# A change to a kernel

A Trainium2 kernel in raw Bass. Each change is traced through the code before it is run; then its result is given, and at the end why.

## The inputs

From the reference program:

~~~python
D_MODEL = 1024
BATCH = 1
SEQ = 512
DEPTH = 1
CHUNK = 64
Q_BLOCK = 128
ROPE_THETA = 500000.0
EPS = 1e-6
NEG = -1e30
MLA_HEADS = 8
MLA_Q_LORA = 384
MLA_KV_LORA = 256
MLA_NOPE = 64
MLA_ROPE = 32
MLA_V = 64
DSA_HEADS = 8
DSA_HEAD_DIM = 64
DSA_ROT = DSA_HEAD_DIM // 4
IDX_HEADS = 8
IDX_DIM = 64
IDX_ROT = IDX_DIM // 4
DSA_TOPK_MAX = 256
N_GROUPS = 8
EXPERTS_PER_GROUP = 4
N_EXPERTS = N_GROUPS * EXPERTS_PER_GROUP
EXPERT_FF = 256
TOPK_IN_GROUP = 2
IN_SIZES = (
    MLA_Q_LORA,
    MLA_KV_LORA,
    MLA_ROPE,
    DSA_HEADS * DSA_HEAD_DIM,
    DSA_HEADS * DSA_HEAD_DIM,
    DSA_HEADS * DSA_HEAD_DIM,
    IDX_HEADS * IDX_DIM,
    IDX_DIM,
    IDX_HEADS,
    D_MODEL,
    D_MODEL,
)
IN_WIDTH = sum(IN_SIZES)
N_META = 16
CONV_WIDTH = D_MODEL
CONV_KERNEL = 31
RWKV_HEAD = 64
RWKV_HEADS = D_MODEL // RWKV_HEAD
RWKV_WIDTH = RWKV_HEADS * RWKV_HEAD
DECAY_LORA = 64
ICLR_LORA = 64
GATE_LORA = 160
D_FF = 2816
FFN_KERNEL = 3
ALPHA = (2.0 * DEPTH) ** 0.25
def setup_inputs(seed=0):
    out = dict(first_inputs(seed))
    for name, value in second_inputs(seed + 1).items():
        if name != "x":
            out[name + "_2"] = value
    return out
def setup_inputs(seed=0):
    import zlib
    import numpy as np
    out = dict(_drawn_inputs(seed))
    spreads = {}
    factors = {'mla_q_norm_g': 2.944, 'b_router_group': 2.857, 'b_router_expert': 3.609}
    for name, (base, spread) in spreads.items():
        noise = np.random.default_rng([zlib.crc32(name.encode()), seed]).standard_normal(out[name].shape)
        drawn = base * np.exp(spread * noise) if base else spread * noise
        out[name] = __import__('jax').numpy.asarray(drawn.astype(out[name].dtype))
    for name, factor in factors.items():
        out[name] = (out[name] * factor).astype(out[name].dtype)
    return out
~~~

## The kernel

This version passes the check below. Parts that the changes do not touch are left out, as marked.

~~~python
from contextlib import ExitStack
import numpy as np
import concourse.bass as bass
from concourse import mybir
F32 = mybir.dt.float32
F32R = mybir.dt.float32r
ALU = mybir.AluOpType
ACT = mybir.ActivationFunctionType
AX = mybir.AxisListType.X
P = 128
D = 1024
KD = D // P
T1 = 512
# ... lines 14 to 24 left out
N_EXP, FF = 32, 256
# ... lines 26 to 28 left out
NF = D_FF // P
ALPHA = 2.0 ** 0.25
RH = 16
CH = 64
# ... lines 33 to 207 left out
def program(nc, x_t, slabs, moe_slabs, params_d, router_bias, const0, const1, const2, out):
    top = ExitStack()
    with top:
        count = [0]
        first_sems = []
        def sem(name, first=None):
            count[0] += 1
            if first is None:
                return top.enter_context(nc.semaphore(name))
            first_sems.append(nc.alloc_semaphore(name=name))
            return first_sems[-1]
        def sbt(ctx, name, shape, dt=F32):
            return ctx.enter_context(nc.sbuf_tensor(name, shape, dt))
        def block():
            return nc.Block(no_gpsimd_drain=True)
        h_d = nc.dram_tensor("h_spill", [P, KD, T2], F32, kind="Internal").ap()
# ... lines 224 to 226 left out
        acc = [top.enter_context(nc.psum_tensor(f"acc{j}", [P, 2, 512], F32)) for j in range(4)]
# ... lines 228 to 233 left out
        def link(e, eng, ins):
            c = chains[e]
            c[1] += 1
            ins.then_inc(c[0], 1)
            eng.wait_ge(c[0], c[1])
        def k0(name, n=P, at=0):
            return c0[:, C0[name] + at:C0[name] + at + n]
# ... lines 241 to 251 left out
        def load_slabs(sp, name=None):
# ... lines 253 to 379 left out
        def normalize(tag, src, dst, kt, t, mean, gain, bias=None, eps=EPS_RMS, func=None, sent=None):
# ... lines 381 to 386 left out
            with ExitStack() as ctx:
# ... lines 388 to 390 left out
                with block() as b:
# ... lines 392 to 406 left out
                    def _(act):
# ... lines 408 to 415 left out
                        nc.scalar.activation(fold(std[:, :], t), A(1, t), ACT.Sqrt,
                                             bias=k0("eps", 1, eps)).then_inc(rooted, 1)
                        if centre:
                            for k in range(kt):
                                wait(act, scaled, k + 1)
                                ins = nc.scalar.activation(dst(k), dst(k), func or ACT.Identity, scale=gain(k),
                                                           bias=bias(k))
                                if sent:
                                    ins.then_inc(sent[0], 1)
# ... lines 425 to 451 left out
        def first_block(xt):
            with ExitStack() as c1x:
# ... lines 454 to 457 left out
                with block() as b:
                    @b.sync
                    def _(sp):
                        sp.dma_start(xt[:, :, :], x_t).then_inc(loaded, 16)
# ... lines 462 to 475 left out
        def enter_second(xt, h, c2):
# ... lines 477 to 479 left out
            with ExitStack() as ex, block() as b:
# ... lines 481 to 511 left out
                def _(act):
                    act.wait_ge(scaled, 1)
                    for k in range(KD):
                        nc.scalar.activation(h[:, k, META:T2], xt[:, k, :], ACT.Copy, scale=pcol("final_norm_g", k)).then_inc(scaled, 1)
                    for k in range(4):
                        nc.scalar.activation(sqx[k][:, :], xt[:, k, :], ACT.Square).then_inc(x_sq, 1)
                    for k in range(KD):
# ... lines 519 to 522 left out
                        if k < 4:
                            act.wait_ge(x_summed, k + 1)
                            nc.scalar.activation(sqx[k][:, :], xt[:, k + 4, :], ACT.Square).then_inc(x_sq, 1)
# ... lines 526 to 531 left out
                def _(dve):
                    tt = nc.vector.tensor_tensor
                    dve.wait_ge(meaned, 1)
                    for k in range(KD):
                        tt(fold(h[:, k, :], T2), fold(h[:, k, :], T2), A(0, T2), ALU.subtract).then_inc(centred, 1)
# ... lines 537 to 540 left out
                    tt(fold(root[:, :], T2), A(1, T2), fold(ease[:, :], T2), ALU.add).then_inc(under, 1)
# ... lines 542 to 544 left out
                    for k in range(KD):
                        tt(h[:, k, :], h[:, k, :], root[:, :], ALU.mult).then_inc(normed, 1)
        def attention_part(att, xt, h, k1):
# ... lines 548 to 551 left out
            gb = sbt(att, "gb", [P, KD, T1])
# ... lines 553 to 576 left out
            with ExitStack() as px:
# ... lines 578 to 584 left out
                with block() as b:
                    sq = lambda i: gb[:, i % 4, :]
                    std = lambda i: gb[:, 4 + i, :]
                    prod = [gb[:, 6, :], gb[:, 7, :]]
# ... lines 589 to 627 left out
                    def _(act):
                        w.begin(act, ["c_q"], hx)
                        def root(j, n):
                            act.wait_ge(c_summed, n)
                            nc.scalar.activation(std(j), acc[2 + j][:, 1, :], ACT.Sqrt, bias=k0("eps", 1, EPS_RMS)).then_inc(c_root, 1)
# ... lines 633 to 670 left out
                logit_ready, logit_out, rel_used = sem("logit_ready", True), sem("logit_out", True), sem("rel_used", True)
                g_ready, g_out = sem("gates_ready", True), sem("gates_out", True)
# ... lines 673 to 683 stand in the diff
                            for u in which:
                                qt, hd = units[u]
                                nk, r0 = (qt + 1) * P, 64 * (hd % 2)
                                if u >= 4:
# ... lines 688 to 694 stand in the diff
                    @b.scalar
                    def _(act):
                        def relus(which):
# ... lines 698 to 714 stand in the diff
                        for u, (qt, hd) in enumerate(units):
                            nk, s = (qt + 1) * P, sel[qt]
# ... lines 717 to 726 stand in the diff
                                continue
                            dve.wait_ge(rel_used, u + 1)
                            link("dve", dve, nc.vector.memset(s[0:64, nk - 64:nk], NEG))
# ... lines 730 to 795 left out
            with ExitStack() as px, block() as b:
# ... lines 797 to 809 left out
                def _(dve):
                    ax.dve(dve)
                    bx.dve(dve)
                    for i in range(16):
                        dve.wait_ge(oy_ready, i + 1)
                        d, g = (h, ga) if i < 8 else (gb, gb)
# ... lines 816 to 818 left out
                def _(pool):
                    w.all_pool(pool, ["w_o_a", "w_o_b"])
                    for i in range(8):
                        pool.wait_ge(oy_out, 9 + i)
                        link("pool", pool, nc.gpsimd.tensor_tensor(h[:, i, :], h[:, i, :], gb[:, i, :], ALU.add))
# ... lines 824 to 826 left out
        def out_projection(xt, h):
            xo_ready, xo_out = sem("xo_ready", True), sem("xo_out", True)
            with ExitStack() as px, block() as b:
# ... lines 830 to 840 left out
                def _(dve):
                    yx.dve(dve)
                    for i in range(8):
                        dve.wait_ge(xo_ready, i + 1)
                        nc.vector.tensor_tensor(xt[:, i, :], xt[:, i, :], acc[i % 4][:, 0, :],
# ... lines 846 to 853 left out
        def attend(kinds):
# ... lines 855 to 858 left out
            with ExitStack() as ax, block() as b:
# ... lines 860 to 868 left out
                def _(pe):
# ... lines 870 to 876 left out
                    def turn(p):
                        for h_ in two:
                            pe.wait_ge(scaled, 2 * p + h_ + 1)
                            if p >= 1:
                                pe.wait_ge(pt_out, 2 * p + h_ - 1)
                            for kt in range(pairs[p][1] + 1):
                                mm = nc.tensor.transpose(acc[2][:, h_, kt * P:(kt + 1) * P],
                                                         sc[p % 2][h_][:, kt * P:(kt + 1) * P], k0("ident"))
                            mm.then_inc(pt_ready, 1)
# ... lines 886 to 955 left out
        def route(h, k1, h_tok, comb, rank, passes):
# ... lines 957 to 959 left out
            with ExitStack() as rx, block() as b:
# ... lines 961 to 980 left out
                def _(pe):
# ... lines 982 to 987 left out
                    for i in range(8):
# ... lines 989 to 991 left out
                        for q in range(4):
                            mm = nc.tensor.transpose(acc[i % 4][:, 1, q * P:(q + 1) * P],
                                                     h[:, 4 * half + q, tok * P:(tok + 1) * P], k0("ident"))
# ... lines 995 to 998 left out
                            nc.tensor.matmul(acc[0][:, 0, 8 * tok:8 * tok + 8], k1("before" if t == tok else "ones"),
                                             hot[:, t, :], start=(t == 0), stop=(t == tok))
# ... lines 1001 to 1004 left out
                def _(dve):
                    v = nc.vector
                    L = lambda ins: link("dve", dve, ins)
# ... lines 1008 to 1013 left out
                    def first_best(x, top, n, rev, tmp, best, signal=None):
# ... lines 1015 to 1018 left out
                        ins = v.tensor_tensor(best, tmp, bc(9, n), ALU.is_equal)
                        if signal is None:
                            L(ins)
                        else:
                            ins.then_inc(signal, 1)
# ... lines 1024 to 1071 left out
        def experts(mx, xt, h, k1):
# ... lines 1073 to 1082 left out
            unused_found, fetched, x_turned, put_back = sem("unused_found", True), sem("rows_fetched", True), sem("rows_turned", True), sem("rows_back", True)
            g_hi, g_lo, c_copied, y_out = sem("g_hi", True), sem("g_lo", True), sem("c_copied", True), sem("y_out", True)
            silued, hid_made, hid_turned = sem("silued", True), sem("hid_made", True), sem("hid_turned", True)
# ... lines 1086 to 1091 stand in the diff
                whi = [sbt(ex, f"moe_whi{j}", [P, 1024], F32R) for j in range(AHEAD)]
                wlo = [sbt(ex, f"moe_wlo{j}", [P, 1024], F32R) for j in range(AHEAD)]
# ... lines 1094 to 1099 left out
                sl, hid = [[sbt(ex, f"{n}{i}", [P, FF]) for i in range(2)] for n in ("silu", "hid")]
                hidt = [[sbt(ex, f"hid_t{i}_{n}", [P, FF], F32R) for n in ("hi", "lo")] for i in range(2)]
# ... lines 1102 to 1132 left out
                def _(pe):
# ... lines 1134 to 1139 left out
                    def turn_rows(n):
                        pe.wait_ge(fetched, n * 16 + 16)
                        for k in range(KD):
                            mm = nc.tensor.transpose(bank(5 + k // 4)[:, k % 4 * P:k % 4 * P + P], rows[:, k * P:(k + 1) * P], k0("ident"))
                            if k % 4 == 3:
                                mm.then_inc(x_turned, 1)
                    def body(n, g):
# ... lines 1147 to 1149 left out
                        def gate_up(e):
                            if e >= 2:
                                pe.wait_ge(hid_made, n * 4 + e - 1)
                            for i in range(4):
# ... lines 1154 to 1157 left out
                                        mm = mmul(bank(e % 2), x[:, k * P:(k + 1) * P], w[:, q * 512:q * 512 + 512],
                                                  start=(k == 0 and m == 0), stop=(k == KD - 1 and m == 2))
# ... lines 1160 to 1169 stand in the diff
                                pe.wait_ge(y_out, n * 2 + 2)
                            pe.wait_ge(hid_lo, n * 4 + e + 1)
                            for f in range(2):
                                hi, lo = slab(number["down", e, f])
                                x_hi_, x_lo_ = hidt[e % 2]
# ... lines 1175 to 1181 left out
                        pe.wait_ge(c_copied, n + 1)
                        list_slots(n + 1, bass.ds(g + 1, 1))
                        gate_up(1)
                        turn(0)
# ... lines 1186 to 1194 stand in the diff
                        down(3)
                    list_slots(0, slice(0, 1))
# ... lines 1197 to 1199 left out
                def _(act):
                    cp_ = lambda d, s_: nc.scalar.activation(d, s_, ACT.Copy)
                    def slots(n):
                        for i in range(2):
                            act.wait_ge(x_turned, n * 2 + i + 1)
                            cp_(hg[0][:, 512 * i:512 * i + 512], bank(5 + i)).then_inc(g_hi, 1)
                    def weights(n):
                        act.wait_ge(listed, n + 1)
                        act.wait_ge(index_made, n + 1)
                        cp_(cs[:, :], bank(7)[:, 0:4]).then_inc(c_copied, 1)
                    def body(n, g):
# ... lines 1211 to 1213 left out
                        def silu(e):
                            act.wait_ge(w_used, n * PER + number["gate_up", e, 3] + 1)
                            if e >= 2:
                                act.wait_ge(hid_made, n * 4 + e - 1)
# ... lines 1218 to 1224 stand in the diff
                        silu(1)
                        turn(0)
                        rounds(8, 12)
# ... lines 1228 to 1237 stand in the diff
                        act.wait_ge(hid_made, n * 4 + 4)
                        weights(n + 1)
                        act.wait_ge(w_used, n * PER + PER)
                        act.wait_ge(y_free, n + 1)
                        for i in range(2):
                            cp_(ys[:, i * 512:i * 512 + 512], bank(2 + i)).then_inc(y_out, 1)
# ... lines 1244 to 1251 left out
                def _(dve):
                    tt = nc.vector.tensor_tensor
                    def make_onehot(group):
                        for t in range(4):
                            ins = nc.vector.tensor_scalar(gm[:, t, :], k1("iota"), rank[:, t, group], None, ALU.is_equal)
                        ins.then_inc(onehot, 1)
# ... lines 1258 to 1264 left out
                    def slots(n):
                        for i in range(2):
                            dve.wait_ge(g_hi, n * 2 + i + 1)
                            at = slice(512 * i, 512 * i + 512)
                            tt(hg[1][:, at], bank(5 + i), hg[0][:, at].bitcast(F32), ALU.subtract).then_inc(g_lo, 1)
                    def body(n, g):
                        def rests(lo, hi):
                            for u in range(lo, hi):
                                rest_slab(dve, tt, n, u + AHEAD)
                        def hidden(e):
# ... lines 1275 to 1279 left out
                            nc.vector.scalar_tensor_tensor(out=hid[e % 2][:, :], in0=sl[e % 2][:, :], scalar=cs[:, e:e + 1],
                                                           in1=bank(e % 2)[:, FF:2 * FF], op0=ALU.mult,
# ... lines 1282 to 1288 stand in the diff
                        dve.wait_ge(index_kept, n + 1)
                        indices(n + 1)
                        make_onehot(bass.ds(g + 2, 1))
                        rests(4, 8)
                        hidden(1)
                        turn(0)
                        rests(8, 12)
# ... lines 1296 to 1305 stand in the diff
                    def next_pass(ps):
                        for half in range(2):
# ... lines 1308 to 1314 left out
                    for u in range(AHEAD):
                        rest_slab(dve, tt, 0, u)
# ... lines 1317 to 1340 left out
            with ExitStack() as ex, block() as b:
# ... lines 1342 to 1350 left out
                def _(pe):
                    for t in range(4):
                        pe.wait_ge(came[t], 16)
                    for k in range(KD):
                        if k >= 4:
                            pe.wait_ge(m_added, k - 3)
                        for t in range(4):
                            mm = nc.tensor.transpose(bank(k % 4)[:, t * P:(t + 1) * P], mt[t][:, k * P:(k + 1) * P], k0("ident"))
                        mm.then_inc(m_turned, 1)
                @b.vector
                def _(dve):
                    for k in range(KD):
                        dve.wait_ge(m_turned, k + 1)
                        nc.vector.tensor_tensor(xt[:, k, :], xt[:, k, :], bank(k % 4), ALU.add).then_inc(m_added, 1)
        def second_block(h, c2):
            def k2(name, n=CH, at=0):
                return c2[:, C2[name] + at:C2[name] + at + n]
            with ExitStack() as rx:
                mixers(rx, h, k2)
            ffn(h)
        def mixers(rx, h, k2):
            spilled = sem("spilled")
            wa, xg = sbt(rx, "wa", [P, T2]), sbt(rx, "xg", [P, 2, T2])
            r, k, v = (sbt(rx, n, [P, KD, T2]) for n in ("rw_r", "rw_k", "rw_v"))
            with ExitStack() as cx:
# ... lines 1376 to 1381 left out
                with ExitStack() as gx, block() as b:
                    sg = [sbt(gx, f"glu_sg{i}", [P, T2]) for i in range(2)]
# ... lines 1384 to 1417 left out
                rw_dest = ([r[:, i, :] for i in range(8)] + [k[:, i, :] for i in range(8)]
                           + [v[:, i, :] for i in range(8)] + [wa[:, :]] + [xg[:, i, :] for i in range(2)])
# ... lines 1420 to 1422 left out
                with ExitStack() as tx, block() as b:
# ... lines 1424 to 1456 left out
                    def _(dve):
# ... lines 1458 to 1460 left out
                        def conv(n):
# ... lines 1462 to 1465 left out
                            if j == 0:
                                ins = nc.vector.tensor_scalar(csum(q), x, tap(q, 0), par[:, o_b + q:o_b + q + 1], ALU.mult, ALU.add)
                            else:
                                d = fold(cv[:, q, :], T2) if j == TAPS - 1 else csum(q)
                                ins = nc.vector.scalar_tensor_tensor(out=d, in0=x, scalar=tap(q, j), in1=csum(q),
                                                                     op0=ALU.mult, op1=ALU.add)
                            ins.then_inc(tapped, 1)
# ... lines 1473 to 1492 left out
                normalize("lnconv", lambda q: cv[:, q, :], lambda q: cv[:, q, :], KD, T2, k0("mean1024"),
                          lambda q: pcol("conv_ln_g", q), lambda q: pcol("conv_ln_b", q), EPS_LN, ACT.Silu)
                ya_out, ya_done = sem("ya_out"), sem("ya_done")
                with ExitStack() as px, block() as b:
# ... lines 1497 to 1517 left out
                    def _(sp):
                        load_slabs(sp, "conv_out")
                        sp.dma_start(h_d, h[:, :, :]).then_inc(spilled, 16)
# ... lines 1521 to 1523 left out
            with ExitStack() as wx:
                a, wc = sbt(wx, "rw_a", [P, KD, T2]), sbt(wx, "rw_wc", [P, KD, 8])
                kk = h
# ... lines 1527 to 1533 stand in the diff
            sq_made, sq_used, rooted, bounded, inverted, owned = (sem("kk_" + n) for n in ("sq", "summed", "root", "bounded", "inverted", "owned"))
            spread, kk_made, scr_made, key_made, scanned = (sem("kk_" + n) for n in ("spread", "made", "scr", "key", "scanned"))
# ... lines 1536 to 1538 left out
            with ExitStack() as nx, block() as b:
# ... lines 1540 to 1547 left out
                of_heads = lambda i: k2("heads", 16, 16 * i)
# ... lines 1549 to 1605 left out
                def _(dve):
                    tt = nc.vector.tensor_tensor
# ... lines 1608 to 1613 left out
                    for i in range(8):
# ... lines 1615 to 1618 left out
                        nc.vector.tensor_tensor_scan(lw[:, i, :], k2("resets", T2), lw[:, i, :], 0.0, ALU.mult,
# ... lines 1620 to 1622 left out
                        tt(k[:, i, :], k[:, i, :], scr[:, i, :], ALU.mult).then_inc(key_made, 1)
                    for i in range(8):
# ... lines 1625 to 1628 left out
                        tt(r[:, i, :], r[:, i, :], e[:, :], ALU.mult)
# ... lines 1630 to 1636 left out
                def _(pool):
                    tt = nc.gpsimd.tensor_tensor
                    nc.gpsimd.tensor_copy(own[:, :, :], k0("ident")[0:16, 0:16].unsqueeze(2).to_broadcast([16, 16, 64])).then_inc(owned, 1)
                    for i in range(8):
                        pool.wait_ge(kk_made, i + 1)
                        pool.wait_ge(scr_made, i + 1)
                        tt(a[:, i, :], a[:, i, :], kk[:, i, :], ALU.mult).then_inc(b_made, 1)
                    for i in range(8):
                        pool.wait_ge(e_dn, i + 1)
                        pool.wait_ge(key_made, i + 1)
                        tt(k[:, i, :], k[:, i, :], ed[i % 2][:, :], ALU.mult)
                        pool.wait_ge(b_made, i + 1)
                        tt(a[:, i, :], a[:, i, :], ed[i % 2][:, :], ALU.mult).then_inc(dn_used, 1)
# ... lines 1650 to 1653 left out
        def recurrence(r, k, v, kk, a, o, wc, k2):
# ... lines 1655 to 1658 left out
            X_, M_, MT_, BACK = 0, 2, 4, 6
# ... lines 1660 to 1663 left out
            def counts():
# ... lines 1665 to 1672 left out
                def back(ti, i):
# ... lines 1674 to 1734 left out
            def did(ins, who, *key):
                sent[who] += 1
                assert plan[who][key] == sent[who], (who, key)
                ins.then_inc(sems[who], 1)
            chunk0 = lambda ti: 2 * ti
            with ExitStack() as nx, block() as b:
# ... lines 1741 to 1751 left out
                def _(pe):
# ... lines 1753 to 1866 left out
                    def back(ti, i):
# ... lines 1868 to 1874 left out
                    def tail(ti):
                        t0, n, chunks, nl = tiles[ti]
                        def turn(w, g, out_bank):
                            for q in range(4):
                                mm = nc.tensor.transpose(bank(out_bank)[0:n, q * P:(q + 1) * P],
                                                         arrays[w][:, 4 * g + q, t0:t0 + n], k0("ident"))
                            did(mm, "pe", ti, "tm", w, g)
# ... lines 1882 to 1943 left out
                    for i in range(N_PIECES):
                        back(NT - 1, i)
                @b.scalar
                def _(act):
                    cp_ = lambda d, s_: nc.scalar.activation(d, s_, ACT.Copy)
                    def front(ti):
                        for u in two:
# ... lines 1951 to 1953 left out
                            did(cp_(at[u][:, :, :], eight(bank(X_ + u))), "act", ti, "at", u)
                    def back(ti, i):
# ... lines 1956 to 1961 left out
                        did(cp_(o[:, :, t], eight(bank(BACK + 1))[:, :, 0:cn]), "act", ti, "ys", j_)
                    def tail(ti):
                        n = tiles[ti][1]
                        def turned(w, from_bank):
                            after(act, "pe", ti, "tm", w, 0)
                            did(cp_(tm[w][0:n, 0:512], bank(from_bank)[0:n, :]), "act", ti, "tm", w, 0)
                        turned(TM_V, BACK)
                        turned(TM_A, X_)
                        for u in two:
                            after(act, "pe", ti, "z", u)
                            did(cp_(z[u][:, :, :], eight(bank(M_ + u))), "act", ti, "z", u)
                        turned(TM_B, BACK)
                        turned(TM_K, X_)
                        for u in two:
                            after(act, "pe", ti, "u0", u)
                            did(cp_(uv[u][:, :, :], eight(bank(M_ + u))), "act", ti, "u0", u)
                        for c in range(len(tiles[ti][2])):
                            after(act, "pe", ti, "g", c)
                            did(cp_(gt[c][:, :, :], eight(bank(MT_ + c))), "act", ti, "g", c)
                    front(0)
                    for ti in range(NT):
                        nl = tiles[ti][3]
                        for l in range(1, nl):
                            for u in two:
                                after(act, "pe", ti, "x", u, l)
                                did(cp_(X[u][:, :, :], eight(bank(X_ + u))), "act", ti, "x", u, l)
                            if ti:
                                back(ti - 1, l - 1)
                        if ti:
                            for i in range(nl - 1, N_PIECES):
                                back(ti - 1, i)
# ... lines 1993 to 1995 left out
                    for i in range(N_PIECES):
                        back(NT - 1, i)
                @b.vector
                def _(dve):
                    tt = nc.vector.tensor_tensor
                    def front(ti):
                        for u in two:
                            after(dve, "pe", ti, "m0", u)
                            link("dve", dve, tt(M[u][:, :, :], eight(bank(M_ + u)), mask("level0_low"), ALU.mult))
                            did(tt(M[u][:, :, :], M[u][:, :, :], mask("eye"), ALU.add), "dve", ti, "m0", u)
                        for u in two:
                            after(dve, "pe", ti, "mt0", u)
                            did(tt(MT[u][:, :, :], eight(bank(MT_ + u)), mask("levels"), ALU.mult), "dve", ti, "mt0", u)
                    def back(ti, i):
                        name, j_ = piece_of(ti, i)
                        if name == "u":
# ... lines 2012 to 2014 left out
                            for u in two:
                                ins = tt(uv[u][rows, :, :], uv[u][rows, :, :], eight(bank(BACK + u)[rows, :]), ALU.add)
                            did(ins, "dve", ti, "u", j_)
                        elif name == "s" and ti < NT - 1:
# ... lines 2019 to 2021 left out
                            link("dve", dve, tt(sn[:, :, :], s[:, :, :], eight(bank(BACK)), ALU.add))
                            did(tt(sn[:, :, :], sn[:, :, :], wc[:, :, cg:cg + 1].to_broadcast([P, 8, 64]), ALU.mult),
                                "dve", ti, "s", j_)
                            after(dve, "dve", ti, "s", j_)
                        elif name == "y":
                            for c, (c0_, cn) in enumerate(tiles[ti][2]):
# ... lines 2028 to 2030 left out
                                did(tt(o[:, :, t], o[:, :, t], eight(bank(BACK + c))[:, :, 0:cn], ALU.add), "dve", ti, "y", c)
                    def tail(ti):
                        n = tiles[ti][1]
                        for u in two:
                            after(dve, "pe", ti, "aak", u)
                            did(tt(aak[u][:, :, :], eight(bank(M_ + u)), mask("strict"), ALU.mult), "dve", ti, "aak", u)
# ... lines 2037 to 2039 left out
                        for name, d, from_bank in (("ark", ark, X_), ("arb", arb, BACK)):
                            for u in two:
                                after(dve, "pe", ti, name, u)
                                did(tt(d[u][:, :, :], eight(bank(from_bank + u)), mask("incl"), ALU.mult), "dve", ti, name, u)
                    link("dve", dve, nc.vector.memset(S[0][:, :, :], 0.0))
                    front(0)
                    for ti in range(NT):
                        nl = tiles[ti][3]
                        for l in range(1, nl):
                            if ti:
                                back(ti - 1, l - 1)
                            for u in two:
# ... lines 2052 to 2054 left out
                                if l < nl - 1:
                                    tt(M[u][:, :, :], M[u][:, :, :], eight(bank(M_ + u)), ALU.add)
                                did(tt(MT[u][:, :, :], MT[u][:, :, :], eight(bank(MT_ + u)), ALU.add), "dve", ti, "m", u, l)
                        if ti:
                            for i in range(nl - 1, N_PIECES):
                                back(ti - 1, i)
# ... lines 2061 to 2063 left out
                    for i in range(N_PIECES):
                        back(NT - 1, i)
                @b.gpsimd
                def _(pool):
                    tt = nc.gpsimd.tensor_tensor
                    def off_diagonal(ti, u, l):
                        did(tt(OT[l % 2][u][:, :, :], at[u][:, :, :], mask("levels", l), ALU.mult), "pool", ti, "ot", u, l)
                    for ti in range(NT):
# ... lines 2072 to 2074 left out
                        for u in two:
                            after(pool, "dve", ti, "mt0", u)
                            did(tt(MT[u][:, :, :], MT[u][:, :, :], mask("eye"), ALU.add), "pool", ti, "mti", u)
                        for l in range(2, tiles[ti][3]):
                            for u in two:
                                if l > 2:
# ... lines 2081 to 2087 stand in the diff
            added, g_ready, gated, sig = (sem("gn_" + n) for n in ("added", "g_ready", "gated", "sig"))
            with ExitStack() as nx, block() as b:
                view = lambda i: xt[:, 2 * i:2 * i + 2, :].rearrange("p a t -> p (a t)")[:, 0:T2]
                sq, prod = [view(0), view(1)], [view(2), view(3)]
                root = sbt(nx, "gn_root", [16, T2])
                of_heads = lambda i: k2("heads", 16, 16 * i)
# ... lines 2094 to 2097 left out
                def _(pe):
# ... lines 2099 to 2105 left out
                    for i in range(8):
                        if i >= 2:
                            pe.wait_ge(centred, i - 1)
                        over(i % 2, k0("mean64"), o[:, i, :]).then_inc(meaned, 1)
# ... lines 2110 to 2112 left out
                        over(3, k0("ones64"), prod[i % 2]).then_inc(bonus, 1)
# ... lines 2114 to 2124 left out
                    def gate(i):
                        if i >= 2:
                            pe.wait_ge(gated, i - 1)
                        for q in range(2):
                            mm = over(2 + i % 2, ring[(n + q) % RING][:, i * P:(i + 1) * P], xg[:, q, :], P, q == 0, q == 1)
# ... lines 2130 to 2139 left out
                def _(act):
                    nc.scalar.activation(xg[:, :, :], xg[:, :, :], ACT.Sigmoid).then_inc(sig, 1)
# ... lines 2142 to 2147 left out
                    nc.scalar.activation(fold(root[:, :], T2), A(2, T2, 16), ACT.Sqrt,
                                         bias=k0("eps", 1, EPS_GN)[0:16, :]).then_inc(rooted, 1)
# ... lines 2150 to 2154 left out
                def _(dve):
                    tt = nc.vector.tensor_tensor
# ... lines 2157 to 2159 left out
                    def gate(i):
                        dve.wait_ge(added, i + 1)
                        dve.wait_ge(g_ready, i + 1)
                        tt(fold(o[:, i, :], T2), fold(o[:, i, :], T2), A(2 + i % 2, T2), ALU.mult).then_inc(gated, 1)
                    product(0)
                    for i in range(8):
                        dve.wait_ge(meaned, i + 1)
                        tt(fold(o[:, i, :], T2), fold(o[:, i, :], T2), A(i % 2, T2), ALU.subtract).then_inc(centred, 1)
# ... lines 2168 to 2172 left out
                        tt(fold(v[:, i, :], T2), fold(v[:, i, :], T2), A(3, T2), ALU.mult).then_inc(bonus_read, 1)
                    dve.wait_ge(rooted, 1)
                    nc.vector.reciprocal(root[:, :], root[:, :]).then_inc(inverted, 1)
                    for i in range(8):
                        dve.wait_ge(spread, i + 1)
                        tt(fold(o[:, i, :], T2), fold(o[:, i, :], T2), A(i % 2, T2), ALU.mult).then_inc(scaled, 1)
# ... lines 2179 to 2183 left out
                def _(pool):
                    nc.gpsimd.tensor_copy(own[:, :, :], k0("ident")[0:16, 0:16].unsqueeze(2).to_broadcast([16, 16, 64])).then_inc(owned, 1)
                    for i in range(8):
                        pool.wait_ge(shifted, i + 1)
                        nc.gpsimd.tensor_tensor(o[:, i, :], o[:, i, :], v[:, i, :], ALU.add).then_inc(added, 1)
# ... lines 2189 to 2195 stand in the diff
            with ExitStack() as px, block() as b:
                hx = Operand(px, "mg", KD, T2)
                w = Weights(px, "mg")
# ... lines 2199 to 2215 stand in the diff
                        nc.scalar.activation(fold(gb[:, i, :], T2), A(i % 4, T2), ACT.Sigmoid,
                                             bias=pcol("b_gate", 8 + i)).then_inc(g_out, 1)
# ... lines 2218 to 2224 left out
            with ExitStack() as px, block() as b:
# ... lines 2226 to 2236 left out
                def _(dve):
                    ox.dve(dve)
                    for i in range(8):
                        dve.wait_ge(o_ready, i + 1)
                        nc.vector.tensor_tensor(fold(gb[:, i, :], T2), fold(gb[:, i, :], T2), A(i % 4, T2),
                                                ALU.mult).then_inc(o_out, 1)
                @b.gpsimd
                def _(pool):
# ... lines 2245 to 2247 left out
                    for i in range(8):
# ... lines 2249 to 2251 left out
                        nc.gpsimd.tensor_tensor(y[:, i, :], y[:, i, :], gb[:, i, :], ALU.add).then_inc(y_done, 1)
# ... lines 2253 to 2282 left out
            normalize("ln1", ht, ht, KD, T2, k0("mean1024"), lambda q: pcol("ln1_g", q), lambda q: pcol("ln1_b", q), EPS_LN)
        def ffn(h):
            up_ready, up_read, tapped, silued, hid_made = (sem("ff_" + n) for n in ("up_ready", "up_read", "tapped", "silued", "hid"))
            dn_ready, dn_out, stored = sem("ff_dn_ready"), sem("ff_dn_out"), sem("out_stored")
            with ExitStack() as fx:
                hid = sbt(fx, "ff_hid", [P, NF, T2])
                with ExitStack() as ux, block() as b:
# ... lines 2290 to 2334 left out
                    def _(pool):
# ... lines 2336 to 2338 left out
                        for f in range(NF):
# ... lines 2340 to 2342 left out
                            nc.gpsimd.tensor_tensor(hid[:, f, :], t[2 * f % 4][:, :], t[(2 * f + 1) % 4][:, :],
# ... lines 2344 to 2381 left out
        with ExitStack() as second:
            with ExitStack() as first:
                xt = first.enter_context(nc.sbuf_tensor("xt", [P, KD, T1], F32, side="right"))
# ... lines 2385 to 2401 left out
~~~

## The check

Each version is built for the chip and then run in the instruction-level simulator with its race detector on. The run must end, and the outputs must be finite and agree with the reference within bounds. A version can fail by a data race, a semaphore race, a deadlock, NaN or inf, wrong values, a read of memory that it has not written, or a refusal by the build. The simulator fills memory that was never written with NaN and refuses most reads of bytes that still belong to an earlier tile.

## Change 1, to the kernel above

~~~diff
--- before.py
+++ after.py
@@ -673,11 +673,11 @@
                 g_names = ["g_a", "g_b"]
                 g_dests = [ga[:, i, :] for i in range(8)] + [gb[:, i, :] for i in range(8)]
                 with ExitStack() as ix, block() as b:
-                    rel = [sbt(ix, f"rel{i}", [P, T1]) for i in range(4)]
+                    rel = [sbt(ix, f"rel{i}", [P, T1]) for i in range(4)] + [gb[:, 4 + i, :] for i in range(4)]
                     best = sbt(ix, "best", [P, 8])
                     units = [(qt, hd) for qt in range(1, 4) for hd in range(HEADS)]
-                    logits_after = {5: range(16, 20), 6: range(20, 24)}
-                    relus_after = {4: range(12, 16), 5: range(16, 20), 11: range(20, 24)}
+                    logits_after = {4: range(20, 24)}
+                    relus_after = {3: range(16, 20), 4: range(20, 24)}
                     @b.tensor
                     def _(pe):
                         def logits(which):
@@ -688,7 +688,7 @@
                                     pe.wait_ge(logit_out, u - 3)
                                 nc.tensor.matmul(acc[u % 4][:, 1, 0:nk], qi[r0:r0 + 64, hd // 2, qt * P:(qt + 1) * P],
                                                  ki[r0:r0 + 64, 0:nk], start=True, stop=True).then_inc(logit_ready, 1)
-                        logits(range(16))
+                        logits(range(20))
                         for j, name in enumerate(g_names):
                             pe_tiles(pe, w, name, KD, 8, hx, T1, g_ready, g_out, first=8 * j,
                                      then=lambda i: logits(logits_after.get(i, ())))
@@ -698,17 +698,19 @@
                             for u in which:
                                 nk = (units[u][0] + 1) * P
                                 act.wait_ge(logit_ready, u + 1)
-                                if u >= 4:
-                                    act.wait_ge(rel_used, u - 3)
-                                nc.scalar.activation(rel[u % 4][:, 0:nk], acc[u % 4][:, 1, 0:nk], ACT.Relu,
+                                if u >= 8:
+                                    act.wait_ge(rel_used, u - 7)
+                                nc.scalar.activation(rel[u % 8][:, 0:nk], acc[u % 4][:, 1, 0:nk], ACT.Relu,
                                                      scale=HD ** -0.5).then_inc(logit_out, 1)
                         def take(i):
                             act.wait_ge(g_ready, i + 1)
+                            if i == 12:
+                                act.wait_ge(rel_used, 24)
                             nc.scalar.activation(g_dests[i], acc[i % 4][:, 0, :], ACT.Sigmoid).then_inc(g_out, 1)
                             relus(relus_after.get(i, ()))
                         for n in slab_range("g_a")[:2]:
                             w.act(act, n)
-                        relus(range(12))
+                        relus(range(16))
                         tile_loop(act, w, [(name, KD, 8) for name in g_names], take)
                     @b.vector
                     def _(dve):
@@ -717,10 +719,10 @@
                             dve.wait_ge(logit_out, u + 1)
                             wt = wi[:, qt, hd:hd + 1]
                             if hd == 0:
-                                ins = nc.vector.tensor_scalar(s[:, :], rel[u % 4][:, 0:nk], wt, None, ALU.mult)
+                                ins = nc.vector.tensor_scalar(s[:, :], rel[u % 8][:, 0:nk], wt, None, ALU.mult)
                             else:
                                 dve.wait_ge(rel_used, u)
-                                ins = nc.vector.scalar_tensor_tensor(out=s[:, :], in0=rel[u % 4][:, 0:nk], scalar=wt,
+                                ins = nc.vector.scalar_tensor_tensor(out=s[:, :], in0=rel[u % 8][:, 0:nk], scalar=wt,
                                                                      in1=s[:, :], op0=ALU.mult, op1=ALU.add)
                             ins.then_inc(rel_used, 1)
                             if hd < HEADS - 1:
@@ -1086,6 +1088,7 @@
             hid_hi, hid_lo, moved_on, stepped = sem("hid_hi", True), sem("hid_lo", True), sem("moved_on", True), sem("pool_stepped", True)
             y_free = sem("y_free", True)
             bank = lambda i: acc[i // 2][:, i % 2, :]
+            hbank = lambda e: bank(4)[:, e % 2 * FF:e % 2 * FF + FF]
             I32 = mybir.dt.int32
             with ExitStack() as ex, block() as b:
                 ringm = [sbt(ex, f"moe_ring{j}", [P, 1024]) for j in range(AHEAD)]
@@ -1160,10 +1163,10 @@
                                 mm.then_inc(w_used, 1)
                         def turn(e):
                             pe.wait_ge(hid_made, n * 4 + e + 1)
-                            if e > 0:
-                                pe.wait_ge(hid_lo, n * 4 + e)
+                            if e > 1:
+                                pe.wait_ge(hid_lo, n * 4 + e - 1)
                             for f in range(2):
-                                mm = nc.tensor.transpose(bank(4)[:, f * P:(f + 1) * P], hid[e % 2][:, f * P:(f + 1) * P], k0("ident"))
+                                mm = nc.tensor.transpose(hbank(e)[:, f * P:(f + 1) * P], hid[e % 2][:, f * P:(f + 1) * P], k0("ident"))
                             mm.then_inc(hid_turned, 1)
                         def down(e):
                             if e == 0:
@@ -1186,9 +1189,9 @@
                         gate_up(2)
                         down(0)
                         turn(1)
+                        turn(2)
                         gate_up(3)
                         turn_rows(n + 1)
-                        turn(2)
                         down(1)
                         turn(3)
                         down(2)
@@ -1218,7 +1221,7 @@
                             nc.scalar.activation(sl[e % 2][:, :], bank(e % 2)[:, 0:FF], ACT.Silu).then_inc(silued, 1)
                         def turn(e):
                             act.wait_ge(hid_turned, n * 4 + e + 1)
-                            cp_(hidt[e % 2][0][:, :], bank(4)[:, 0:FF]).then_inc(hid_hi, 1)
+                            cp_(hidt[e % 2][0][:, :], hbank(e)).then_inc(hid_hi, 1)
                         rounds(0, 4)
                         silu(0)
                         rounds(4, 8)
@@ -1228,10 +1231,10 @@
                         silu(2)
                         rounds(12, 14)
                         turn(1)
+                        turn(2)
                         rounds(14, 18)
                         silu(3)
                         slots(n + 1)
-                        turn(2)
                         rounds(18, 20)
                         turn(3)
                         rounds(20, 22)
@@ -1282,7 +1285,7 @@
                                                            op1=ALU.mult).then_inc(hid_made, 1)
                         def turn(e):
                             dve.wait_ge(hid_hi, n * 4 + e + 1)
-                            tt(hidt[e % 2][1][:, :], bank(4)[:, 0:FF], hidt[e % 2][0][:, :].bitcast(F32),
+                            tt(hidt[e % 2][1][:, :], hbank(e), hidt[e % 2][0][:, :].bitcast(F32),
                                ALU.subtract).then_inc(hid_lo, 1)
                         rests(0, 4)
                         hidden(0)
@@ -1296,10 +1299,10 @@
                         hidden(2)
                         rests(12, 14)
                         turn(1)
+                        turn(2)
                         rests(14, 18)
                         hidden(3)
                         slots(n + 1)
-                        turn(2)
                         rests(18, 20)
                         turn(3)
                         rests(20, 24)
@@ -1527,7 +1530,7 @@
                 decay_and_keys(wa, r, k, v, kk, a, wc, k2)
                 recurrence(r, k, v, kk, a, a, wc, k2)
                 with ExitStack() as gx:
-                    group_norm_and_gate(sbt(gx, "gn_scratch", [P, KD, T1]), r, k, v, a, xg, k2)
+                    group_norm_and_gate(sbt(gx, "gn_scratch", [P, KD, T1]), r, k, v, a, xg, k2, h)
                 merge(h, r, k, a)
         def decay_and_keys(wa, r, k, v, kk, a, wc, k2):
             tanhed, up_ready, up_read = sem("tanhed"), sem("wu_ready"), sem("wu_read")
@@ -2081,7 +2084,7 @@
                                     after(pool, "pe", ti, "x", u, l - 2)
                                 off_diagonal(ti, u, l)
                     pool.wait_ge(pool_did, len(plan["pool"]))
-        def group_norm_and_gate(xt, r, k, v, o, xg, k2):
+        def group_norm_and_gate(xt, r, k, v, o, xg, k2, h):
             meaned, centred, squared, varred, rooted = (sem("gn_" + n) for n in ("meaned", "centred", "squared", "varred", "rooted"))
             inverted, spread, scaled, shifted = (sem("gn_" + n) for n in ("inverted", "spread", "scaled", "shifted"))
             prod_made, bonus, bonus_read = (sem("gn_" + n) for n in ("prod", "bonus", "bonus_read"))
@@ -2189,7 +2192,10 @@
                     pool.wait_ge(added, 8)
                 @b.sync
                 def _(sp):
+                    h_back = sem("gn_h_back")
+                    sp.dma_start(h[:, :, :], h_d).then_inc(h_back, 16)
                     load_slabs(sp, "g_up")
+                    sp.wait_ge(h_back, 16)
         def merge(h, y, gb, o):
             back = sem("unspilled")
             g_ready, g_out, o_ready, o_out, y_done = (sem("mg_" + n) for n in ("g_ready", "g_out", "o_ready", "o_out", "y_done"))
@@ -2199,17 +2205,14 @@
                 hx.start(lambda q: h[:, q, :])
                 @b.sync
                 def _(sp):
-                    sp.dma_start(h[:, :, :], h_d).then_inc(back, 16)
-                    sp.wait_ge(back, 16)
                     sp.dma_start(y[:, :, :], y_d).then_inc(back, 16)
                     load_slabs(sp, "gate_b")
-                    sp.wait_ge(back, 32)
+                    sp.wait_ge(back, 16)
                 @b.tensor
                 def _(pe):
                     pe_tiles(pe, w, "gate_b", KD, 8, hx, T2, g_ready, g_out)
                 @b.scalar
                 def _(act):
-                    act.wait_ge(back, 16)
                     w.begin(act, ["gate_b"], hx)
                     def take(i):
                         act.wait_ge(g_ready, i + 1)
~~~

### Trace

1. The diff, hunk by hunk.
- `rel` grows from 4 to 8 entries; entries 4..7 alias `gb[:, 4..7, :]`. `logits_after` and `relus_after` are re-keyed.
- PE issues `logits(range(20))` up front.
- ACT `relus` uses `rel[u % 8]` and waits `rel_used >= u - 7`; `take(12)` waits `rel_used >= 24`; `relus(range(16))` up front.
- DVE reads `rel[u % 8]`.
- `hbank(e)` is columns `e % 2 * 256` to `+256` of `bank(4)`.
- PE `turn(e)` writes `hbank(e)` and waits `hid_lo >= n*4+e-1` only for `e > 1`.
- PE `turn(2)` moves directly behind `turn(1)`.
- ACT `turn` reads `hbank(e)`; its `turn(2)` moves behind `turn(1)`.
- DVE likewise.
- `group_norm_and_gate` takes `h` and reloads it from `h_d` under a new semaphore `h_back`.
- `merge` loses that reload, SP's wait on `back >= 16` after it, and ACT's wait; the last SP wait becomes 16.

2. Index logits, counts. `units` has 3 × 8 = 24 entries. PE covers 0..19, then 20..23 after tile 4. ACT covers 0..15, 16..19 after `take(3)`, 20..23 after `take(4)`. All 24 are covered once on each engine. For `qt = 3`, `nk = 512 = T1`, so `gb[:, 4+i, 0:nk]` is in bounds and is fp32 SBUF, legal for ACT and DVE.

3. Can this block deadlock? PE logit u waits `logit_out >= u - 3`. Logit 19 needs 16, which `relus(range(16))` supplies without any gate tile. Relu 15 waits `rel_used >= 8`, which DVE reaches after `logit_out >= 8`. PE then runs tiles 0..4. Logit 20 needs `logit_out >= 17`, relu 16, issued after `take(3)`, which needs only `g_ready >= 4`. Logit 23 needs 20, relu 19, same group. Relu 20 follows `take(4)` and needs `logit_ready >= 21`, issued after PE tile 4. `take(12)` needs `rel_used >= 24`, and every relu was issued before it. `pe_tiles` and `tile_loop` are left out; the printed waits form no cycle.

4. Does the alias on `gb` collide? Slot reuse: relu u overwrites the slot of unit u − 8, whose DVE read raises `rel_used` to u − 7; the wait matches (u = 8 waits 1, u = 23 waits 16). Each slot is written by its relu before DVE reads it, under `logit_out >= u + 1`. `g_dests[12..15]` are `gb[:, 4..7]`; `act.wait_ge(rel_used, 24)` at `i == 12` puts those sigmoids after the last DVE read, and after the relus that DVE waited for. The earlier uses `std` and `prod` of those columns belong to the previous block. This part closes on that wait.

5. Experts, n = 0, PE order after the change: `gate_up(2)`, `down(0)`, `turn(1)`, `turn(2)`, `gate_up(3)`. The waits:
- `turn(1)`: `hid_made >= 2` only. The dropped wait `hid_lo >= 1` is supplied by `down(0)` just before it, `pe.wait_ge(hid_lo, n * 4 + e + 1)` = 1.
- `turn(2)`: `hid_made >= 3`, `hid_lo >= 1`.
- `turn(3)`: `hid_made >= 4`, `hid_lo >= 2`.
Before the change `turn(2)` waited `hid_lo >= 2` and `turn(3)` waited `hid_lo >= 3`, so `bank(4)` had no reader left when PE wrote it.

6. Does `turn(2)` write `bank(4)` while it is read? `bank(4)` is `acc[2][:, 0, :]`, 512 fp32 = 2 KiB, one bank. `hbank(1)` is bytes 1024..2047 and `hbank(2)` is bytes 0..1023 of it, both on all 128 partitions. PE `turn(1)` raises `hid_turned` to 2, which releases ACT's `cp_(hidt[1][0], hbank(1))`; that raises `hid_hi` to 2 and releases DVE's subtract reading `hbank(1)`. PE `turn(2)` waits for neither: `hid_lo >= 1` was met at `down(0)`, and `hid_made >= 3` comes from `hidden(2)`, which DVE issues before its own `turn(1)`. So the two transposes into columns 0..255 may run while ACT or DVE reads columns 256..511. The Trainium skill, "PSUM — Partial Sum Buffer", states that two engines on one bank and quadrant collide even at different addresses, and that guards go by bank. Nothing orders this pair: a bank conflict.

7. A second pair follows from it. After `hid_turned` = 3, ACT `turn(2)` reads `hbank(2)` directly after its `turn(1)`, which has just released DVE's read of `hbank(1)`. ACT's only printed wait is `hid_turned >= 3`, which no longer implies `hid_lo >= 2`. The same page counts a ScalarE read against a VectorE read of one bank as a collision.

8. Is `hidt[0]` overwritten under a matmul? ACT `turn(2)` writes `hidt[0][0]`, which `down(0)` reads. It waits `hid_turned >= 3`, attached to the last transpose of PE `turn(2)`, issued after `down(0)`. The Trainium skill, "TensorE: Matmul & The Clock Gate", says matmuls complete in program order, so that increment covers `down(0)`. For `turn(3)` against `down(1)` the PE order is `down(1)`, `turn(3)`, covered the same way.

9. `turn(3)` writes `hbank(3)`, columns 256..511, after `hid_lo >= 2`, so the readers of those bytes are done. Readers of `hbank(2)` finish at `hid_lo` = 3, which is first waited for in `down(2)`, after `turn(3)`. `hid_made >= 4` comes from `hidden(3)`, issued on DVE after `turn(2)`; whether it waits on `hid_lo` lies in lines left out. Next trip, n = 1: `turn(0)` follows `down(3)` of n = 0, which waited `hid_lo >= 4`, so the bank is free there. The unguarded pair of step 6 returns on every trip (n = 1: `hid_lo >= 5`, needed 6).

10. Deadlock from the reorder? PE `turn(2)` needs `hidden(2)`, which needs `silu(2)`, which needs `w_used` from `gate_up(2)`, all earlier. ACT `turn(2)` now precedes `rounds(14, 18)`; PE reaches `turn(2)` before `gate_up(3)`, the natural consumer of later slabs. The slab numbering, `AHEAD`, `rounds` and `rest_slab` are left out, so this is not decided in full; the printed waits show no cycle.

11. The reload of `h`. `kk = h` was last used in `recurrence`, a finished block, and `kk` is not passed to `group_norm_and_gate`. `h_d` was written under `spilled` in an earlier block. `sp.wait_ge(h_back, 16)` holds SP until the data has landed, before the block ends, which replaces ACT's removed wait in `merge`. There `back` now has one DMA, `y`, and one SP wait at 16. Other waits on `back` may stand in the lines of `merge` that are left out; one at 32 would never be met, but it lies in the second block, after the experts.

12. Weighing. The index changes close on `act.wait_ge(rel_used, 24)` and `rel_used >= u - 7`; the reload closes on `h_back`. The missing order between PE `turn(2)` and the ACT and DVE reads of `bank(4)` is in the printed waits, holds on every schedule as an absent edge, and is met in the first trip of `experts`, ahead of anything in `merge`. The bytes are disjoint, so the result turns on the detector tracking PSUM by bank, which the check lists among its races. The forecast is a data race, a PSUM bank conflict on `bank(4)`.

Verdict before the run: it fails with a data race (chance of passing: 14 in 100).

### Result

The version failed with a data race.

~~~text
PsumBankConflict: PSUM bank conflict (core 0): PE WRITE(acc2) and the earlier Activation READ(acc2) both use PSUM bank 4, partitions 0-31, and nothing orders them: the earlier instruction is Activation instruction #485 and engine PE is only synchronized with Activation instructions through #482.
Prior Instruction I-5875 : ACT Activation wait:S[hid_turned]>=R[Activation_tmp_5872] out=[dt.float32r@hid_t1_hi_set:[[256, 128], [1, 256]]] in=[dt.float32@acc2_set+256:[[1024, 128], [1, 256]], 0, 1, 0] func=ActivationFunctionType.Copy  update:S[hid_hi]++1
Current Instruction I-5625 :  PE Matmult wait:S[hid_lo]>=R[PE_tmp_5560] out=[dt.float32@acc2_set:[[1024, 128], [1, 128]]] in=[dt.float32@c0_set:[[516, 128], [1, 128]], dt.float32@hid0_set:[[256, 128], [1, 128]]] start_tensor_calc=True stop_tensor_calc=True is_transpose=True tile_size=(128, 128) tile_position=(0, 0) 
~~~

## Trying a fix

Step 6 found it: I-5875 is ACT `turn(1)` reading `acc2_set+256` into `hid_t1_hi`; I-5625 is PE `turn(2)`, transposing `hid0` into `acc2_set`. Activation #485 lies beyond #482. PE must wait for `hid_lo` of expert `e - 1`, which also cures step 7's pair and `turn(3)`.

~~~diff
--- before.py
+++ after.py
@@ -1164,6 +1164,6 @@
                         def turn(e):
                             pe.wait_ge(hid_made, n * 4 + e + 1)
-                            if e > 1:
-                                pe.wait_ge(hid_lo, n * 4 + e - 1)
+                            if e > 0:
+                                pe.wait_ge(hid_lo, n * 4 + e)
                             for f in range(2):
                                 mm = nc.tensor.transpose(hbank(e)[:, f * P:(f + 1) * P], hid[e % 2][:, f * P:(f + 1) * P], k0("ident"))
~~~

With `hid_lo >= n*4+2`, `turn(2)` follows ACT's and DVE's reads of `hbank(1)`; `turn(3)` follows those of `hbank(2)`. No printed cycle appears: both engines run `turn(1)` before `turn(2)`, needing nothing from `gate_up(3)` in printed waits. The early `turn(2)` and both halves stay. The left-out `rounds` remain a risk, as does a left-out wait for 32 on `back` in `merge`, which now reaches only 16. Chance of passing: 80 in 100.

The patched version passed the check.

The run confirms that the restored wait orders PE `turn(2)` behind both readers of `hbank(1)`; no chip ran it. It cures the fault but gives up the overlap for which `hbank` was split: the halves no longer buy any, while the early `turn(2)` stays. "cures step 7's pair and `turn(3)`" is right for step 7's pair but counts too much for `turn(3)`: `hid_made >= 4` already put ACT's read of `hbank(2)` before it, and DVE issues its own read of `hbank(2)` before `hidden(3)`. Doubts over left-out lines met no failure here; no hunk was tested alone.

## Why change 1 failed

The rule comes from the Trainium skill, "PSUM — Partial Sum Buffer": two engines on one bank and quadrant must be ordered, even at disjoint columns. Before the change `pe.wait_ge(hid_lo, n * 4 + e)` gave that order, because `hid_lo` counts DVE's subtracts and each of them follows ACT's copy through `hid_hi`.

On a chip, by that page, an overlap in time raises `PSUM_COLLISION` (status 1004) and readers mostly get wrong data (not run).

The trace in hindsight. Step 6 decided it. One clause of step 12 is false: the check lists data races and semaphore races and does not name tracking of PSUM by bank; only the message shows that. Step 9 left more open than it had to: DVE waits `hid_hi >= 3` in `turn(2)` before it issues `hidden(3)`, so `hid_made >= 4` already put ACT's read of `hbank(2)` before PE `turn(3)`.

Step 7's pair was not reported; in the patched version `hid_turned >= 3` implies `hid_lo >= 2` again, which closes it. Steps 3, 9, 10 and 11 rested on left-out lines. The patched version keeps the eight `rel` slots, the early `turn(2)` and the moved reload of `h`, and its run ended without a report, so the doubts of step 3 (`pe_tiles`, `tile_loop`), step 10 (slab order) and step 11 (a wait on `back` at 32) are closed in the simulator.

To carry over. When a change double-buffers inside one 2 KiB PSUM bank and loosens a wait on that ground, check that every two accesses to that bank by different engines in one 32-partition quadrant are still ordered, an ACT read against a DVE read included; separate columns do not separate the accesses.
